# A change to a kernel

A Trainium2 kernel in Tile. Each change is traced through the code before it is run; then its result is given, and at the end why.

## The inputs

From the reference program:

~~~python
D_MODEL = 2048
BATCH = 1
SEQ = 1024
DEPTH = 1
N_MIXERS = 3
EXPAND = 2
D_INNER = EXPAND * D_MODEL
CHUNK = 128
A_GROUPS = 8
A_GROUP_DIM = D_INNER // A_GROUPS
B_GROUPS = 8
B_GROUP_DIM = D_INNER // B_GROUPS
POOL_WINDOWS = (2, 4, 8, 16)
C_GROUPS = len(POOL_WINDOWS)
C_GROUP_DIM = D_INNER // C_GROUPS
EPS = 1e-6
kernel_name = "hybrid_gmlp_fnet_pool_encoder"
_drawn_inputs = setup_inputs
def setup_inputs(seed: int = 0) -> dict:
    key = jax.random.key(seed)
    ks = jax.random.split(key, 20)
    na, nb, nc = _layers_of_kind(0), _layers_of_kind(1), _layers_of_kind(2)
    f32 = jnp.float32
    nrm = lambda k, shape, s: jax.random.normal(k, shape, f32) * s
    din = D_MODEL ** -0.5
    dout = D_INNER ** -0.5
    return {
        "x": jax.random.normal(ks[0], (BATCH, SEQ, D_MODEL), f32),
        "a_norm": 1.0 + nrm(ks[1], (na, D_MODEL), 0.05),
        "a_w_in": nrm(ks[2], (na, D_MODEL, 3 * D_INNER), din),
        "a_v_gain": 1.0 + nrm(ks[3], (na, D_INNER), 0.05),
        "a_w_s": nrm(ks[4], (na, A_GROUPS, CHUNK, CHUNK), 0.5 * CHUNK ** -0.5),
        "a_b_s": 1.0 + nrm(ks[5], (na, A_GROUPS, CHUNK), 0.1),
        "a_w_out": nrm(ks[6], (na, D_INNER, D_MODEL), dout),
        "b_norm": 1.0 + nrm(ks[7], (nb, D_MODEL), 0.05),
        "b_w_in": nrm(ks[8], (nb, D_MODEL, 2 * D_INNER), din),
        "b_w_mix": nrm(ks[9], (nb, B_GROUPS, B_GROUP_DIM, B_GROUP_DIM), B_GROUP_DIM ** -0.5),
        "b_w_out": nrm(ks[10], (nb, D_INNER, D_MODEL), dout),
        "c_norm": 1.0 + nrm(ks[11], (nc, D_MODEL), 0.05),
        "c_w_in": nrm(ks[12], (nc, D_MODEL, 2 * D_INNER), din),
        "c_w_mix": nrm(ks[13], (nc, C_GROUPS, C_GROUP_DIM, C_GROUP_DIM), C_GROUP_DIM ** -0.5),
        "c_scale": 1.0 + nrm(ks[14], (nc, D_INNER), 0.1),
        "c_w_out": nrm(ks[15], (nc, D_INNER, D_MODEL), dout),
        "final_norm": 1.0 + nrm(ks[16], (D_MODEL,), 0.05),
    }
def setup_inputs(seed=0):
    import zlib
    import numpy as np
    out = dict(_drawn_inputs(seed))
    spreads = {}
    factors = {'a_v_gain': 6.355}
    for name, (base, spread) in spreads.items():
        noise = np.random.default_rng([zlib.crc32(name.encode()), seed]).standard_normal(out[name].shape)
        drawn = base * np.exp(spread * noise) if base else spread * noise
        out[name] = __import__('jax').numpy.asarray(drawn.astype(out[name].dtype))
    for name, factor in factors.items():
        out[name] = (out[name] * factor).astype(out[name].dtype)
    return out
~~~

## The kernel

This version passes the check below.

~~~python
from contextlib import ExitStack
import concourse.bass as bass
import concourse.tile as tile
from concourse import mybir
from concourse._compat import with_exitstack
F32 = mybir.dt.float32
F32R = mybir.dt.float32r
AF = mybir.ActivationFunctionType
ALU = mybir.AluOpType
PSUM = bass.MemoryType.PSUM
DRAM = bass.MemoryType.DRAM
P = 128
EPS = 1e-6
A_OF = {1: (11, 1, 22), 2: (21, 1, 22), 3: (11,), 4: (22,), 5: (11, 1, 12), 6: (21, -1, 11), 7: (12, -1, 22)}
B_OF = {1: (11, 1, 22), 2: (11,), 3: (12, -1, 22), 4: (21, -1, 11), 5: (22,), 6: (11, 1, 12), 7: (21, 1, 22)}
IN_ORDER = (1, 2, 5, 4, 3, 7, 6)
FIRST_ORDER = (5, 3, 6, 1, 2, 4, 7)
OUT_ORDER = (3, 5, 2, 4, 1, 7, 6)
TO_C = {1: ((11, 1), (22, 1)), 2: ((21, 1), (22, -1)), 3: ((12, 1), (22, 1)), 4: ((11, 1), (21, 1)),
        5: ((12, 1), (11, -1)), 6: ((22, 1),), 7: ((11, 1),)}
DONE_AFTER = {3: (), 5: (12,), 2: (), 4: (21,), 1: (), 7: (11,), 6: (22,)}
@with_exitstack
def gmlp_kernel(ctx, tc, x, xT, g_in, w_in, gain, wsT, bsT, w_out, fnorm, out):
    nc = tc.nc
    S, D = x.shape
    E = w_out.shape[0]
    NCH = S // P
    HCH = NCH // 2
    HT = S // 2
    G = wsT.shape[0]
    C = E // G
    CB = C // P
    JI = D // P // 4
    JO = E // P // 4
    NV = G // 2
    Q = 32
    AHEAD, LOADS = 2, 3
    main = ctx.enter_context(tc.tile_pool(name="main", bufs=1))
    ps = ctx.enter_context(tc.tile_pool(name="ps", bufs=1, space=PSUM))
    dram = ctx.enter_context(tc.tile_pool(name="dram", bufs=1, space=DRAM))
    SLOTS = {"big": 25, "hl": 6, "sum": 3, "ax": 16}
    def slot(tag, name, dt=F32):
        return main.tile([P, 2, C], dt, tag=tag, name=name, bufs=SLOTS[tag])
    def bank_set(n, name):
        return [ps.tile([P, 2, 512], F32, tag=f"set{n}_{t}", name=f"{name}_{t}") for t in range(2)]
    def const(shape, name):
        return main.tile(shape, F32, tag=name, name=name)
    g_sb = const([P, D // P], "g_sb")
    nc.gpsimd.dma_start(out=g_sb, in_=g_in)
    bs_sb = const([P, G], "bs_sb")
    nc.gpsimd.dma_start(out=bs_sb, in_=bsT)
    mhalf = const([P, NCH], "mhalf")
    nc.gpsimd.memset(mhalf, -0.5)
    ws_sb = const([P, G, P], "ws_sb")
    rv = const([P, NCH], "rv")
    ssv = const([P, NCH, G], "ssv")
    ssv_t = const([P, NCH], "ssv_t")
    ss_t = const([P, NCH], "ss_t")
    rx = [const([P, HCH], f"rx{h}") for h in range(2)]
    m_all = const([P, NCH], "m_all")
    def inv_rms(ss, width, r):
        m = m_all if ss.shape[1] > 1 else main.tile([P, 1], F32, tag="m_inv", name="m_inv", bufs=2)
        nc.vector.tensor_scalar(out=m, in0=ss, scalar1=1.0 / width, scalar2=EPS, op0=ALU.mult, op1=ALU.add)
        nc.gpsimd.tensor_tensor(out=r, in0=m, in1=mhalf[:, : ss.shape[1]], op=ALU.pow)
    def split(raw, hi, lo):
        nc.scalar.activation(out=hi, in_=raw, func=AF.Copy)
        nc.vector.tensor_tensor(out=lo, in0=raw, in1=hi.bitcast(F32), op=ALU.subtract)
    def split_y(raw, hi, lo):
        rv_, hv = [t.rearrange("p u (q m t) -> p (u q) m t", m=HCH, t=Q) if t is raw else
                   t.rearrange("p a b -> p (a b)").rearrange("p (m n t) -> p n m t", m=HCH, t=Q) for t in (raw, hi)]
        nc.scalar.activation(out=hv, in_=rv_, func=AF.Copy)
        rm, hm, lm = rv_.rearrange("p n m t -> p m n t"), hv.rearrange("p n m t -> p m n t"), None
        lm = lo.rearrange("p a b -> p (a b)").rearrange("p (m n t) -> p m n t", m=HCH, t=Q)
        nc.vector.tensor_tensor(out=lm, in0=rm, in1=hm.bitcast(F32), op=ALU.subtract)
    def mm3(acc, ah, al, bh, bl, start, stop, on=False):
        nc.tensor.matmul(out=acc, lhsT=ah, rhs=bh, start=start, stop=False, skip_group_check=on)
        nc.tensor.matmul(out=acc, lhsT=ah, rhs=bl, start=False, stop=False, skip_group_check=on)
        nc.tensor.matmul(out=acc, lhsT=al, rhs=bh, start=False, stop=stop, skip_group_check=on)
    def combine(of, load, tag, name):
        if len(of) == 1:
            return load(of[0])
        a, b = load(of[0]), load(of[2])
        s = slot("sum", name)
        nc.vector.tensor_tensor(out=s, in0=a, in1=b, op=ALU.add if of[1] > 0 else ALU.subtract)
        return s
    strips = [((E + 2 * i * C), (E + (2 * i + 1) * C)) for i in range(NV)]
    strips += [(g * C, 2 * E + g * C) for g in range(G)]
    outs = [(0, C), (2 * C, 3 * C)]
    steps = [("in", s, p, j) for s in range(len(strips)) for p in (IN_ORDER if s else FIRST_ORDER) for j in range(JI)]
    n_in = len(steps)
    steps += [("out", s, p, j) for p in OUT_ORDER for s in range(len(outs)) for j in range(JO)]
    v_dram = [[dram.tile([P, HCH, C], F32, tag=f"v{g}_{h}", name=f"v{g}_{h}") for h in range(2)] for g in range(G)]
    y_dram = [[dram.tile([C, HT], F32, tag=f"y{g}_{h}", name=f"y{g}_{h}") for h in range(2)] for g in range(G)]
    a_dram = {(p, j): [dram.tile([P, 2, HT], F32, tag=f"a{p}_{j}{l}", name=f"a{p}_{j}{l}") for l in "hl"]
              for p in IN_ORDER for j in range(JI)}
    wraw, yraw, wparts, aparts = {}, {}, {}, {}
    hx = {}
    def load_w(step, block, us=None):
        kind, s, p, j = step
        mat, cols, n = (w_in, strips, JI) if kind == "in" else (w_out, outs, JO)
        key = (kind, s, 0 if kind == "in" else p, block, j)
        if key not in wraw or us is not None:
            k = ((block // 10 - 1) * n + j) * 2 * P
            col = cols[s][block % 10 - 1]
            if key not in wraw:
                wraw[key] = slot("big", "w_raw")
            order = "(u p) c -> p u c" if kind == "in" else "(p u) c -> p u c"
            src = mat[k:k + 2 * P, col:col + C].rearrange(order, p=P)
            us = slice(0, 2) if us is None else us
            nc.sync.dma_start(out=wraw[key][:, us], in_=src[:, us])
        return wraw[key]
    def load_y(step, block):
        _, _, p, j = step
        key = (p, block, j)
        if key not in yraw:
            g, b = divmod(((block % 10 - 1) * JO + j) * 2, CB)
            if g == G - 1 and halves_of_y[0] < 2 * G:
                work_all()
            yraw[key] = slot("big", "y_raw")
            nc.gpsimd.dma_start(
                out=yraw[key], in_=y_dram[g][block // 10 - 1][b * P:(b + 2) * P].rearrange("(p u) t -> p u t", p=P))
        return yraw[key]
    def prefetch(i):
        if i >= len(steps):
            return
        kind, s, p, j = step = steps[i]
        for block in B_OF[p][::2]:
            load_w(step, block)
        if kind == "in" and s > 0:
            parts = [slot("big", f"a_{l}", F32R) for l in ("hi", "lo")]
            for t, d in zip(parts, a_dram[p, j]):
                nc.sync.dma_start(out=t.bitcast(F32), in_=d)
            aparts[i] = parts
        if kind == "out" and s == 0:
            for block in A_OF[p][::2]:
                load_y(step, block)
    def feed_x(i):
        step = steps[i]
        of, j = A_OF[step[2]], step[3]
        key = lambda block: ((block % 10 - 1) * JI + j, block // 10 - 1)
        hi, lo = aparts[i] = [slot("ax", f"a_{l}", F32R) for l in ("hi", "lo")]
        g_of = lambda block, u: g_sb[:, key(block)[0] * 2 + u:key(block)[0] * 2 + u + 1]
        raw = hx[key(of[0])]
        if len(of) > 1 and of[0] % 10 != of[2] % 10:
            raw2, hs = hx[key(of[2])], slot("sum", "a_sum")
            for u in range(2):
                nc.scalar.activation(out=hs[:, u], in_=raw2[:, u], func=AF.Copy, scale=g_of(of[2], u))
                nc.vector.scalar_tensor_tensor(
                    out=hs[:, u], in0=raw[:, u], scalar=g_of(of[0], u), in1=hs[:, u], op0=ALU.mult, op1=ALU.add)
                if i == 0:
                    split(hs[:, u], hi[:, u], lo[:, u])
            if i:
                split(hs, hi, lo)
        else:
            if len(of) > 1:
                hs = slot("sum", "a_sum")
                nc.vector.tensor_tensor(
                    out=hs, in0=raw, in1=hx[key(of[2])], op=ALU.add if of[1] > 0 else ALU.subtract)
                raw = hs
            for u in range(2):
                nc.scalar.activation(out=hi[:, u], in_=raw[:, u], func=AF.Copy, scale=g_of(of[0], u))
                nc.vector.scalar_tensor_tensor(
                    out=lo[:, u], in0=raw[:, u], scalar=g_of(of[0], u), in1=hi[:, u].bitcast(F32),
                    op0=ALU.mult, op1=ALU.subtract)
        owed.append(zip((hi, lo), a_dram[step[2], j]))
        while len(owed) > (2 if i < n_first - 1 else 0):
            for t, d in owed.pop(0):
                nc.gpsimd.dma_start(out=d, in_=t.bitcast(F32))
    owed = []
    n_first = len(IN_ORDER) * JI
    def feed(i):
        if i >= len(steps):
            return
        kind, s, p, j = step = steps[i]
        if kind == "in" and s == 0:
            feed_x(i)
        elif kind == "out" and s == 0:
            raw = combine(A_OF[p], lambda b: load_y(step, b), "sum", "a_sum")
            tag = "big" if (p == OUT_ORDER[0] and j >= JO - 4) or (p == OUT_ORDER[-1] and j == JO - 1) else "ax"
            parts = [slot(tag, f"a_{l}", F32R) for l in ("hi", "lo")]
            split_y(raw, *parts)
            aparts[i] = parts
        elif kind == "out":
            aparts[i] = aparts[i - JO]
        raw = combine(B_OF[p], lambda b: load_w(step, b), "sum", "w_sum")
        wparts[i] = [slot("hl", f"w_{l}", F32R) for l in ("hi", "lo")]
        for us in (slice(0, 1), slice(1, 2)) if i == 0 else (slice(0, 2),):
            split(raw[:, us], *[t[:, us] for t in wparts[i]])
    soon, later = [], []
    def work(us=2.3):
        while soon or (later and us > 0):
            cost, what = (soon or later).pop(0)
            us -= cost
            what()
    def work_all():
        while soon or later:
            work(1e9)
    ones = slot("ax", "ones")
    nc.vector.memset(ones, 1.0)
    eye = ones[:, 1, :P]
    nc.gpsimd.affine_select(
        out=eye, in_=ones[:, 0, :P], pattern=[[-1, P]], compare_op=ALU.is_equal, fill=0.0, base=0, channel_multiplier=1)
    order_x = [jj for j in range(JI) for jj in (j, JI + j)]
    sums = {}
    def load_x(jj, h, us=None):
        if (jj, h) not in hx:
            hx[jj, h] = slot("big", "x_t")
        src = xT[jj * 2 * P:(jj + 1) * 2 * P, h * HT:(h + 1) * HT].rearrange("(u p) c -> p u c", p=P)
        us = slice(0, 2) if us is None else us
        nc.sync.dma_start(out=hx[jj, h][:, us], in_=src[:, us])
    def square_x(jj, h):
        sq = slot("ax", "sq_x")
        nc.scalar.activation(out=sq, in_=hx[jj, h], func=AF.Square)
        if h in sums:
            nc.vector.tensor_tensor(out=sums[h], in0=sums[h], in1=sq, op=ALU.add)
        else:
            sums[h] = sq
    def scale_x(h):
        sq = sums[h]
        nc.vector.tensor_tensor(out=sq[:, 0], in0=sq[:, 0], in1=sq[:, 1], op=ALU.add)
        ss_x = bank_set(0, f"ss_x{h}")[0]
        nc.tensor.matmul(out=ss_x[:, 0], lhsT=ones[:, 0, :P], rhs=sq[:, 0], start=True, stop=True)
        dv = sq[:, 1].rearrange("p (b c) -> p b c", c=P)
        nc.vector.tensor_tensor(
            out=dv, in0=ss_x[:, 0].rearrange("p (b c) -> p b c", c=P),
            in1=eye.rearrange("p (a c) -> p a c", a=1).broadcast_to([P, HCH, P]), op=ALU.mult)
        cs = slice(h * HCH, (h + 1) * HCH)
        nc.vector.tensor_reduce(out=ss_t[:, cs], in_=dv, axis=mybir.AxisListType.X, op=ALU.add)
        nc.vector.tensor_scalar(
            out=m_all[:, cs], in0=ss_t[:, cs], scalar1=1.0 / D, scalar2=EPS, op0=ALU.mult, op1=ALU.add)
        nc.gpsimd.tensor_tensor(out=rx[h], in0=m_all[:, cs], in1=mhalf[:, cs], op=ALU.pow)
    def first_step(i):
        if 2 <= i < 10:
            load_x(i - 2, 1)
        if i == 4:
            nc.gpsimd.dma_start(out=ws_sb, in_=wsT.rearrange("g q p -> q g p"))
        if 1 <= i < 17:
            h, n = divmod(i - 1, 8)
            square_x(order_x[n] if h == 0 else n, h)
        if i in (9, 17):
            scale_x(i // 10)
        if i in (10, 20):
            for t in range(2):
                later.append((0, lambda t=t, act=waiting[i // 10]: act(t)))
    waiting = {}
    nc.scalar.activation(out=m_all, in_=mhalf, func=AF.Copy)
    for us in (slice(0, 1), slice(1, 2)):
        load_x(0, 0, us)
        load_x(JI, 0, us)
        load_w(steps[0], B_OF[steps[0][2]][0], us)
    for j in range(1, JI):
        load_x(j, 0)
        load_x(JI + j, 0)
        if j < LOADS:
            prefetch(j)
    def finish_v(g, half, t, c, v, gains):
        if c == 0:
            sqs[0] = slot("ax", "sq_v")
        n = half * HCH + 2 * t + c
        nc.scalar.activation(out=sqs[0][:, c], in_=v[:, c], func=AF.Square, accum_out=ssv[:, n, g:g + 1])
        nc.vector.tensor_tensor(out=v[:, c], in0=v[:, c], in1=gains[:, g % 2], op=ALU.mult)
        if c == 1:
            nc.gpsimd.dma_start(out=v_dram[g][half][:, 2 * t:2 * t + 2], in_=v)
    sqs = {}
    def finish_rv():
        nc.vector.tensor_reduce(out=ssv_t, in_=ssv, axis=mybir.AxisListType.X, op=ALU.add)
        inv_rms(ssv_t, E, rv)
    spatial = {}
    def load_v(g, c):
        h, t = divmod(c, 2)
        spatial["v", c] = slot("ax", "v_raw")
        nc.gpsimd.dma_start(out=spatial["v", c], in_=v_dram[g][h][:, 2 * t:2 * t + 2])
    def prepare_spatial(g, c):
        vr = spatial.pop(("v", c))
        vp = [slot("ax", f"v_{l}", F32R) for l in ("hi", "lo")]
        split(vr, *vp)
        if c % 2 == 0:
            spatial["w"] = slot("ax", "ws_hl", F32R).rearrange("p a (l b) -> p a l b", l=4)
        ws = spatial["w"]
        for u in range(2):
            n = 2 * c + u
            at = 2 * (c % 2) + u
            wh, wl = ws[:, 0, at], ws[:, 1, at]
            nc.scalar.activation(out=wh, in_=ws_sb[:, g], func=AF.Copy, scale=rv[:, n:n + 1])
            nc.vector.scalar_tensor_tensor(
                out=wl, in0=ws_sb[:, g], scalar=rv[:, n:n + 1], in1=wh.bitcast(F32),
                op0=ALU.mult, op1=ALU.subtract)
            spatial[n] = wh, wl, vp[0][:, u], vp[1][:, u]
    def apply_spatial(g, half, n_set, prod):
        banks = bank_set(n_set, f"sv{g}_{half}")
        for m in range(HCH):
            sv = banks[m // 2][:, m % 2]
            wh, wl, vh, vl = spatial[half * HCH + m]
            mm3(sv, wh, wl, vh, vl, True, True)
        for m in range(HCH):
            sv = banks[m // 2][:, m % 2]
            y = prod[m // 2][:, m % 2]
            nc.vector.scalar_tensor_tensor(
                out=y, in0=sv, scalar=bs_sb[:, g:g + 1], in1=y, op0=ALU.add, op1=ALU.mult)
        for m in range(HCH):
            later.append((0.8, lambda m=m: finish_y(g, half, m, prod[m // 2][:, m % 2])))
    def spatial_step(k, g, cs, n_set):
        for c, at in enumerate((0, 1, 4, 6)):
            if k == at:
                load_v(g, c)
        for c, at in enumerate((2, 3, 6, 8)):
            if k == at:
                prepare_spatial(g, c)
        if k in (6, 10):
            work(0)
            half = k // 10
            apply_spatial(g, half, n_set[half], cs[11 + 10 * half])
    yts = {}
    def finish_y(g, half, m, y):
        if m == 0:
            yts[0] = [slot("ax", f"y_t{n}").rearrange("p a (b c) -> p (a b) c", c=P) for n in range(2)]
        yv = y.rearrange("t (n b c) -> t n b c", n=2, c=Q)
        for n in range(2):
            nc.vector.transpose(out=yts[0][n][:, :, m * Q:(m + 1) * Q], in_=yv[:, n])
        if m == HCH - 1:
            yd = y_dram[g][half].rearrange("(n b c) t -> n c b t", n=2, c=Q)
            for n in range(2):
                for q in range(P // Q):
                    nc.gpsimd.dma_start(out=yd[n, :, :, q * P:(q + 1) * P], in_=yts[0][n][q * Q:(q + 1) * Q])
            halves_of_y[0] += 1
    halves_of_y = [0]
    def products(i, banks, fresh, ms=range(4)):
        _, _, p, j = steps[i]
        (ah, al), (bh, bl) = aparts[i], wparts[i]
        last = j == (JI if i < n_in else JO) - 1
        at = [t.rearrange("p a (m c) -> p a m c", c=P) if i < n_in else
              t.rearrange("p a b -> p (a b)").rearrange("p (m a c) -> p a m c", a=2, c=P) for t in (ah, al)]
        for u in range(2):
            for m in ms:
                mm3(banks[m // 2][:, m % 2], at[0][:, u, m], at[1][:, u, m], bh[:, u], bl[:, u],
                    fresh and j == 0 and u == 0, last and u == 1, not fresh)
    def advance(i):
        prefetch(i + LOADS)
        feed(i + AHEAD)
    for i in range(AHEAD):
        feed(i)
    i = 0
    before = None
    for s in range(len(strips)):
        is_v = s < NV
        g = s - NV
        a = (s - 1) % 2
        b = 1 - a
        sets, cs, gains = {}, {}, None
        mixing = g, cs, (b, a)
        if is_v:
            gains = slot("ax", "gain_b")
            load_gains = lambda s=s, gains=gains: nc.gpsimd.dma_start(
                out=gains.rearrange("p a b -> p (a b)"),
                in_=gain[:, 2 * s * C:2 * (s + 1) * C].broadcast_to([P, 2 * C]))
        def act(block, t, src, s=s, g=g, is_v=is_v, cs=cs, gains=gains):
            half, n = block // 10 - 1, block % 10 - 1
            d = cs[block][t]
            for c in range(2):
                at = 2 * t + c
                nc.scalar.activation(
                    out=d[:, c], in_=src[:, c], func=AF.Gelu_apprx_tanh if is_v or n == 0 else AF.Silu,
                    scale=rx[half][:, at:at + 1])
            if is_v:
                for c in range(2):
                    later.append((0.7, lambda c=c: finish_v(2 * s + n, half, t, c, d, gains)))
            elif block in (11, 22):
                u = cs[10 * (half + 1) + 1][t]
                gt = cs[10 * (half + 1) + 2][t]
                soon.append((1.2, lambda: nc.vector.tensor_tensor(out=u, in0=u, in1=gt, op=ALU.mult)))
        def end_of(p, banks, s=s, cs=cs, act=act):
            for t in range(2):
                if s == 0 and p in (5, 1):
                    if t == 0 and p == 5:
                        cs["u"] = [slot("ax", f"u{t}") for t in range(2)]
                    if p == 5:
                        soon.append((0, lambda t=t: nc.scalar.activation(
                            out=cs["u"][t], in_=banks[t], func=AF.Copy, scale=-1.0)))
                    else:
                        soon.append((1.2, lambda t=t: nc.vector.tensor_tensor(
                            out=cs["u"][t], in0=cs["u"][t], in1=banks[t], op=ALU.add)))
                elif p == 1:
                    if t == 0:
                        cs["u"] = [slot("ax", f"u{t}") for t in range(2)]
                    soon.append((0, lambda t=t: nc.scalar.activation(out=cs["u"][t], in_=banks[t], func=AF.Copy)))
                elif p in (2, 5):
                    soon.append((1.2, lambda t=t: nc.vector.tensor_tensor(
                        out=cs["u"][t], in0=cs["u"][t], in1=banks[t], op=ALU.subtract)))
                    if s == 0:
                        soon.append((1.2, lambda t=t: nc.vector.tensor_tensor(
                            out=cs[22][t], in0=cs[22][t], in1=cs["u"][t], op=ALU.add)))
                        waiting[2] = lambda t: act(22, t, cs[22][t])
                elif s == 0 and p == 6:
                    if t == 0:
                        cs[22] = [slot("ax", f"c22_{t}") for t in range(2)]
                    soon.append((0, lambda t=t: nc.scalar.activation(out=cs[22][t], in_=banks[t], func=AF.Copy)))
                elif p in (4, 3):
                    block = 21 if p == 4 else 12
                    if t == 0:
                        cs[block] = [slot("ax", f"c{block}_{t}") for t in range(2)]
                    if s == 0 and p == 3:
                        soon.append((0, lambda t=t: nc.scalar.activation(out=cs[12][t], in_=banks[t], func=AF.Copy)))
                        waiting[1] = lambda t: act(12, t, cs[12][t])
                    else:
                        soon.append((0, lambda t=t, block=block: act(block, t, banks[t])))
                else:
                    block = 11 if p == 7 else 22
                    if t == 0:
                        us = cs["u"]
                        new = s > 0 and p == 7
                        cs[block] = [slot("ax", f"c{block}_{t}") for t in range(2)] if new else us
                    def last(t=t, block=block):
                        nc.vector.tensor_tensor(out=cs[block][t], in0=us[t], in1=banks[t], op=ALU.add)
                        act(block, t, cs[block][t])
                    soon.append((1.2, last))
        for p in IN_ORDER if s else FIRST_ORDER:
            fresh = p in (1, 2, 5)
            if s == 0:
                work(0)
            if fresh:
                sets[p] = bank_set(b if p == (2 if s else 1) else a, f"m{p}")
            chain = sets[{4: 2, 7: 2, 3: 5, 6: 5}.get(p, p)]
            for j in range(JI):
                advance(i)
                if is_v and i % n_first == 6:
                    load_gains()
                if not is_v and p in (7, 6):
                    spatial_step(4 * IN_ORDER.index(p) + j - 20, *mixing)
                elif p == 1 and s > NV:
                    spatial_step(8 + j, *before)
                products(i, chain, fresh)
                if s == 0:
                    first_step(i)
                work(2.3 if s else 1.4)
                i += 1
            end_of(p, chain)
            if p == 2 and s == NV:
                work_all()
                finish_rv()
        before = mixing
    NB = D // C
    xv, ov = [r.rearrange("(h t u p) d -> h t p u d", h=2, t=2, p=P) for r in (x, out)]
    sso = [main.tile([P, HCH, NB], F32, tag=f"sso{h}", name=f"sso{h}") for h in range(2)]
    acc = {}
    fn_b = []
    finished = []
    def init_acc(s, block):
        if (s, block) in acc:
            return
        acc[s, block] = [slot("big", f"o{block}_{t}") for t in range(2)]
        col = outs[s][block % 10 - 1]
        for t in range(2):
            nc.gpsimd.dma_start(out=acc[s, block][t], in_=xv[block // 10 - 1, t, :, :, col:col + C])
    def add_to(s, block, sign, t, banks):
        d = acc[s, block][t]
        nc.vector.tensor_tensor(out=d, in0=d, in1=banks[t], op=ALU.add if sign > 0 else ALU.subtract)
    def squares(s, block, t, cs=(0, 1)):
        n = outs[s][block % 10 - 1] // C
        h = block // 10 - 1
        sq = slot("sum", "sq_o")
        for c in cs:
            nc.scalar.activation(out=sq[:, c], in_=acc[s, block][t][:, c], func=AF.Square,
                                 accum_out=sso[h][:, 2 * t + c, n:n + 1])
    def times_fn(s, block, t, cs=(0, 1)):
        n = outs[s][block % 10 - 1] // C
        for c in cs:
            d = acc[s, block][t][:, c]
            nc.vector.tensor_tensor(out=d, in0=d, in1=fn_b[n // 2][:, n % 2], op=ALU.mult)
    ros, last_block = {}, {}
    def scale_rows(h, m):
        ss = main.tile([P, 1], F32, tag="ss", name="ss", bufs=4)
        ro = main.tile([P, 1], F32, tag="ro", name="ro", bufs=4)
        nc.vector.tensor_reduce(out=ss, in_=sso[h][:, m], axis=mybir.AxisListType.X, op=ALU.add)
        inv_rms(ss, D, ro)
        ros[h, m] = ro
    def finish_rows(h, m):
        ro = ros.pop((h, m))
        for s in range(2):
            for n in range(2):
                block = 10 * (h + 1) + n + 1
                d = acc[s, block][m // 2][:, m % 2]
                if (s, block) == (1, 22):
                    d = last_block[m]
                if n == s:
                    nc.vector.tensor_scalar(out=d, in0=d, scalar1=ro, scalar2=None, op0=ALU.mult)
                else:
                    nc.scalar.activation(out=d, in_=d, func=AF.Copy, scale=ro)
                col = outs[s][n]
                nc.sync.dma_start(out=ov[h, m // 2, :, m % 2, col:col + C], in_=d)
    n_set = a
    for p in OUT_ORDER:
        for s in range(len(outs)):
            n_set ^= 1
            banks = bank_set(n_set, f"o{p}_{s}")
            last = p == OUT_ORDER[-1] and s == 1
            for j in range(JO):
                if j == JO // 2:
                    for block, _ in TO_C[p]:
                        init_acc(s, block)
                    if p == OUT_ORDER[-2] and s == 1:
                        for n in range(2):
                            fn_b.append(slot("ax", f"fn_b{n}"))
                            nc.gpsimd.dma_start(
                                out=fn_b[n].rearrange("p a b -> p (a b)"),
                                in_=fnorm[:, 2 * n * C:2 * (n + 1) * C].broadcast_to([P, 2 * C]))
                        for s_, block in finished:
                            for t in range(2):
                                later.append((1.4, lambda s_=s_, block=block, t=t: times_fn(s_, block, t)))
                    if p == OUT_ORDER[-1] and s == 1:
                        for m in range(HCH):
                            later.append((0.3, lambda m=m: scale_rows(0, m)))
                        for m in range(HCH):
                            later.append((0.9, lambda m=m: finish_rows(0, m)))
                if p == OUT_ORDER[0] and s == 0 and j < 3:
                    spatial_step(8 + j, *before)
                advance(i)
                if not last or j < JO - 2:
                    products(i, banks, True)
                work(2.3 if s == 1 else 0.6 if len(A_OF[p]) > 1 else 1.1)
                i += 1
            if last:
                work_all()
                for m in range(HCH):
                    for ii in (i - 2, i - 1):
                        products(ii, banks, True, (m,))
                    block = DONE_AFTER[p][0]
                    d = acc[s, block][m // 2][:, m % 2]
                    nc.vector.tensor_tensor(out=d, in0=d, in1=banks[m // 2][:, m % 2], op=ALU.add)
                    squares(s, block, m // 2, (m % 2,))
                    if m % 2 == 0:
                        scaled = slot("hl", "o_fn")
                    n = outs[s][block % 10 - 1] // C
                    nc.vector.tensor_tensor(out=scaled[:, m % 2], in0=d, in1=fn_b[n // 2][:, n % 2], op=ALU.mult)
                    last_block[m] = scaled[:, m % 2]
                    scale_rows(1, m)
                    finish_rows(1, m)
                continue
            due = [(1.2, lambda s=s, block=block, sign=sign, t=t, banks=banks: add_to(s, block, sign, t, banks))
                   for t in range(2) for block, sign in TO_C[p]]
            for block in DONE_AFTER[p]:
                finished.append((s, block))
                for t in range(2):
                    due.append((0, lambda s=s, block=block, t=t: squares(s, block, t)))
                    if fn_b:
                        due.append((1.4, lambda s=s, block=block, t=t: times_fn(s, block, t)))
            later[:0] = due
def kernel(**inputs):
    import numpy as _np
    import concourse.bacc as _bacc
    import concourse.tile as _tile
    from concourse import mybir as _mybir
    from concourse.bass_utils import run_bass_kernel_spmd as _run
    x = _np.asarray(inputs["x"])[0]
    d = x.shape[1]
    laid = {
        "x": x,
        "xT": x.T,
        "g_in": _np.asarray(inputs["a_norm"])[0].reshape(d // P, P).T,
        "w_in": _np.asarray(inputs["a_w_in"])[0],
        "gain": _np.asarray(inputs["a_v_gain"]),
        "wsT": _np.asarray(inputs["a_w_s"])[0].transpose(0, 2, 1),
        "bsT": _np.asarray(inputs["a_b_s"])[0].T,
        "w_out": _np.asarray(inputs["a_w_out"])[0],
        "fnorm": _np.asarray(inputs["final_norm"]).reshape(1, d),
    }
    nc = _bacc.Bacc("TRN2", target_bir_lowering=False, num_devices=1)
    arrays, args = {}, []
    for name, a in laid.items():
        a = _np.ascontiguousarray(a)
        arrays[f"in_{name}"] = a
        args.append(nc.dram_tensor(f"in_{name}", a.shape, _mybir.dt.from_np(a.dtype), kind="ExternalInput").ap())
    args.append(nc.dram_tensor("out", x.shape, _mybir.dt.float32, kind="ExternalOutput").ap())
    with _tile.TileContext(nc) as tc:
        gmlp_kernel(tc, *args)
    r = _run(nc, [arrays], core_ids=[0])
    return r.results[0]["out"].reshape(inputs["x"].shape)
~~~

## The check

Each version is built for the chip and then run in the instruction-level simulator with its race detector on. The run must end, and the outputs must be finite and agree with the reference within bounds. A version can fail by a data race, a semaphore race, a deadlock, NaN or inf, wrong values, a read of memory that it has not written, or a refusal by the build. The simulator fills memory that was never written with NaN and refuses most reads of bytes that still belong to an earlier tile. Tile gives a tile its slot at its first write; tiles of one tag take their slots in the order in which the code first writes them, while other ready work may be reordered; a deadlock over slots is found when the kernel is built.

## Change 1, to the kernel above

~~~diff
--- before.py
+++ after.py
@@ -15,6 +15,8 @@
 B_OF = {1: (11, 1, 22), 2: (11,), 3: (12, -1, 22), 4: (21, -1, 11), 5: (22,), 6: (11, 1, 12), 7: (21, 1, 22)}
 IN_ORDER = (1, 2, 5, 4, 3, 7, 6)
 FIRST_ORDER = (5, 3, 6, 1, 2, 4, 7)
+DEEP = (2, 5)
+REST_ORDER = (1, 4, 3, 7, 6)
 OUT_ORDER = (3, 5, 2, 4, 1, 7, 6)
 TO_C = {1: ((11, 1), (22, 1)), 2: ((21, 1), (22, -1)), 3: ((12, 1), (22, 1)), 4: ((11, 1), (21, 1)),
         5: ((12, 1), (11, -1)), 6: ((22, 1),), 7: ((11, 1),)}
@@ -38,7 +40,7 @@
     main = ctx.enter_context(tc.tile_pool(name="main", bufs=1))
     ps = ctx.enter_context(tc.tile_pool(name="ps", bufs=1, space=PSUM))
     dram = ctx.enter_context(tc.tile_pool(name="dram", bufs=1, space=DRAM))
-    SLOTS = {"big": 25, "hl": 6, "sum": 3, "ax": 16}
+    SLOTS = {"big": 21, "hl": 6, "sum": 3, "ax": 20}
     def slot(tag, name, dt=F32):
         return main.tile([P, 2, C], dt, tag=tag, name=name, bufs=SLOTS[tag])
     def bank_set(n, name):
@@ -86,29 +88,38 @@
     strips = [((E + 2 * i * C), (E + (2 * i + 1) * C)) for i in range(NV)]
     strips += [(g * C, 2 * E + g * C) for g in range(G)]
     outs = [(0, C), (2 * C, 3 * C)]
-    steps = [("in", s, p, j) for s in range(len(strips)) for p in (IN_ORDER if s else FIRST_ORDER) for j in range(JI)]
+    HT2 = HT // 2
+    steps = [("in", s, p, j) for s in range(2) for p in (IN_ORDER if s else FIRST_ORDER) for j in range(JI)]
+    for s in range(2, len(strips), 2):
+        steps += [("deep", s, (p, q), j) for p in DEEP for q in IN_ORDER for j in range(JI // 2)]
+        steps += [("in", s + n, p, j) for n in range(2) for p in REST_ORDER for j in range(JI)]
     n_in = len(steps)
     steps += [("out", s, p, j) for p in OUT_ORDER for s in range(len(outs)) for j in range(JO)]
     v_dram = [[dram.tile([P, HCH, C], F32, tag=f"v{g}_{h}", name=f"v{g}_{h}") for h in range(2)] for g in range(G)]
     y_dram = [[dram.tile([C, HT], F32, tag=f"y{g}_{h}", name=f"y{g}_{h}") for h in range(2)] for g in range(G)]
     a_dram = {(p, j): [dram.tile([P, 2, HT], F32, tag=f"a{p}_{j}{l}", name=f"a{p}_{j}{l}") for l in "hl"]
               for p in IN_ORDER for j in range(JI)}
+    d_dram = {(p, q): [dram.tile([P, 2, C], F32, tag=f"d{p}_{q}{l}", name=f"d{p}_{q}{l}") for l in "hl"]
+              for p in DEEP for q in IN_ORDER}
     wraw, yraw, wparts, aparts = {}, {}, {}, {}
     hx = {}
     def load_w(step, block, us=None):
         kind, s, p, j = step
-        mat, cols, n = (w_in, strips, JI) if kind == "in" else (w_out, outs, JO)
-        key = (kind, s, 0 if kind == "in" else p, block, j)
+        mat, cols, n = (w_out, outs, JO) if kind == "out" else (w_in, strips, JI)
+        key = (kind, s, 0 if kind == "in" and not (s > 1 and (p, block) == (6, 11)) else p, block, j)
         if key not in wraw or us is not None:
             k = ((block // 10 - 1) * n + j) * 2 * P
             col = cols[s][block % 10 - 1]
             if key not in wraw:
                 wraw[key] = slot("big", "w_raw")
-            order = "(u p) c -> p u c" if kind == "in" else "(p u) c -> p u c"
+            order = "(p u) c -> p u c" if kind == "out" else "(u p) c -> p u c"
             src = mat[k:k + 2 * P, col:col + C].rearrange(order, p=P)
             us = slice(0, 2) if us is None else us
             nc.sync.dma_start(out=wraw[key][:, us], in_=src[:, us])
         return wraw[key]
+    def load_deep(step, block):
+        _, s, (p, q), j = step
+        return load_w(("deep", s + block % 10 - 1, p, 2 * (block // 10 - 1) + j), 11 if p == 2 else 22)
     def load_y(step, block):
         _, _, p, j = step
         key = (p, block, j)
@@ -124,11 +135,17 @@
         if i >= len(steps):
             return
         kind, s, p, j = step = steps[i]
-        for block in B_OF[p][::2]:
-            load_w(step, block)
-        if kind == "in" and s > 0:
+        if kind == "deep":
+            for block in B_OF[p[1]][::2]:
+                load_deep(step, block)
+        else:
+            for block in B_OF[p][::2]:
+                load_w(step, block)
+        if kind == "deep" and j > 0:
+            aparts[i] = aparts[i - 1]
+        elif kind == "deep" or (kind == "in" and s > 0):
             parts = [slot("big", f"a_{l}", F32R) for l in ("hi", "lo")]
-            for t, d in zip(parts, a_dram[p, j]):
+            for t, d in zip(parts, d_dram[p] if kind == "deep" else a_dram[p, j]):
                 nc.sync.dma_start(out=t.bitcast(F32), in_=d)
             aparts[i] = parts
         if kind == "out" and s == 0:
@@ -182,7 +199,10 @@
             aparts[i] = parts
         elif kind == "out":
             aparts[i] = aparts[i - JO]
-        raw = combine(B_OF[p], lambda b: load_w(step, b), "sum", "w_sum")
+        if kind == "deep":
+            raw = combine(B_OF[p[1]], lambda b: load_deep(step, b), "sum", "w_sum")
+        else:
+            raw = combine(B_OF[p], lambda b: load_w(step, b), "sum", "w_sum")
         wparts[i] = [slot("hl", f"w_{l}", F32R) for l in ("hi", "lo")]
         for us in (slice(0, 1), slice(1, 2)) if i == 0 else (slice(0, 2),):
             split(raw[:, us], *[t[:, us] for t in wparts[i]])
@@ -300,10 +320,10 @@
         for m in range(HCH):
             later.append((0.8, lambda m=m: finish_y(g, half, m, prod[m // 2][:, m % 2])))
     def spatial_step(k, g, cs, n_set):
-        for c, at in enumerate((0, 1, 4, 6)):
+        for c, at in enumerate((0, 1, 4, 5)):
             if k == at:
                 load_v(g, c)
-        for c, at in enumerate((2, 3, 6, 8)):
+        for c, at in enumerate((2, 3, 6, 7)):
             if k == at:
                 prepare_spatial(g, c)
         if k in (6, 10):
@@ -324,6 +344,28 @@
                     nc.gpsimd.dma_start(out=yd[n, :, :, q * P:(q + 1) * P], in_=yts[0][n][q * Q:(q + 1) * Q])
             halves_of_y[0] += 1
     halves_of_y = [0]
+    raws = {}
+    def whole(i):
+        _, _, p, j = steps[i]
+        raws[p, j] = slot("ax", "a_raw")
+        hi, lo = aparts[i]
+        nc.vector.tensor_tensor(out=raws[p, j], in0=hi.bitcast(F32), in1=lo.bitcast(F32), op=ALU.add)
+    def deep_parts(p, q):
+        of = A_OF[q]
+        hi, lo = [slot("ax", f"d_{l}", F32R).rearrange("p a (b c) -> p (a b) c", c=HT2) for l in ("hi", "lo")]
+        def block(b, j):
+            return raws[p, 2 * (b % 10 - 1) + j][:, :, (b // 10 - 1) * HT2:(b // 10) * HT2]
+        if len(of) > 1:
+            both = slot("sum", "d_sum").rearrange("p a (b c) -> p (a b) c", c=HT2)
+            for j in range(2):
+                nc.vector.tensor_tensor(out=both[:, 2 * j:2 * j + 2], in0=block(of[0], j), in1=block(of[2], j),
+                                        op=ALU.add if of[1] > 0 else ALU.subtract)
+            split(both, hi, lo)
+        else:
+            for j in range(2):
+                split(block(of[0], j), hi[:, 2 * j:2 * j + 2], lo[:, 2 * j:2 * j + 2])
+        for t, d in zip((hi, lo), d_dram[p, q]):
+            nc.gpsimd.dma_start(out=d.rearrange("p a (b c) -> p (a b) c", c=HT2), in_=t.bitcast(F32))
     def products(i, banks, fresh, ms=range(4)):
         _, _, p, j = steps[i]
         (ah, al), (bh, bl) = aparts[i], wparts[i]
@@ -334,12 +376,64 @@
             for m in ms:
                 mm3(banks[m // 2][:, m % 2], at[0][:, u, m], at[1][:, u, m], bh[:, u], bl[:, u],
                     fresh and j == 0 and u == 0, last and u == 1, not fresh)
+    def deep_product(i, bank, fresh):
+        j = steps[i][3]
+        (ah, al), (bh, bl) = [[t.rearrange("p a (b c) -> p (a b) c", c=HT2) for t in aparts[i]], wparts[i]]
+        for u in range(2):
+            for m in range(2):
+                t = slice(m * P, (m + 1) * P)
+                mm3(bank[:, m], ah[:, 2 * j + u, t], al[:, 2 * j + u, t], bh[:, u], bl[:, u],
+                    fresh and j == 0 and u == 0, j == 1 and u == 1, not fresh)
+    when = [0.0]
+    for step in steps:
+        when.append(when[-1] + (0.5 if step[0] == "deep" else 1.0))
+    fetched, fed = [LOADS], [AHEAD]
     def advance(i):
-        prefetch(i + LOADS)
+        while fetched[0] < len(steps) and when[fetched[0]] <= when[i] + LOADS:
+            prefetch(fetched[0])
+            fetched[0] += 1
         feed(i + AHEAD)
     for i in range(AHEAD):
         feed(i)
     i = 0
+    deep = {}
+    def deep_stage(s, n_set):
+        nonlocal i
+        tiles = {}
+        for n, p in enumerate(DEEP):
+            for q in IN_ORDER:
+                fresh = q in (1, 2, 5)
+                if fresh:
+                    n_s, t = {(0, 1): (n_set, 0), (0, 2): (n_set, 1), (0, 5): (1 - n_set, 0),
+                              (1, 1): (1 - n_set, 1), (1, 2): (n_set, 0), (1, 5): (n_set, 1)}[n, q]
+                    tiles[q] = ps.tile([P, 2, 512], F32, tag=f"set{n_s}_{t}", name=f"d{p}_{q}")
+                bank = tiles[{4: 2, 7: 2, 3: 5, 6: 5}.get(q, q)]
+                for j in range(JI // 2):
+                    advance(i)
+                    if n == 0 and s > NV:
+                        at = {(1, 0): 8, (1, 1): 9, (2, 0): 10}.get((q, j))
+                        if at:
+                            spatial_step(at, *before)
+                    deep_product(i, bank, fresh)
+                    work(0.1 if j else 0)
+                    i += 1
+                end_deep(p, q, bank)
+            if n == 0 and s == NV:
+                work_all()
+                finish_rv()
+    def end_deep(p, q, bank):
+        if q == 1:
+            deep["u"] = slot("ax", "d_u")
+            soon.append((0, lambda u=deep["u"]: nc.scalar.activation(out=u, in_=bank, func=AF.Copy)))
+        elif q in (2, 5):
+            soon.append((1.2, lambda u=deep["u"]: nc.vector.tensor_tensor(out=u, in0=u, in1=bank, op=ALU.subtract)))
+        elif q in (4, 3):
+            d = deep[p, 21 if q == 4 else 12] = slot("ax", f"d{p}")
+            soon.append((0, lambda: nc.scalar.activation(out=d, in_=bank, func=AF.Copy)))
+        else:
+            u = deep["u"]
+            d = deep[p, 11 if q == 7 else 22] = slot("ax", f"d{p}") if q == 7 else u
+            soon.append((1.2, lambda: nc.vector.tensor_tensor(out=d, in0=u, in1=bank, op=ALU.add)))
     before = None
     for s in range(len(strips)):
         is_v = s < NV
@@ -370,7 +464,25 @@
                 soon.append((1.2, lambda: nc.vector.tensor_tensor(out=u, in0=u, in1=gt, op=ALU.mult)))
         def end_of(p, banks, s=s, cs=cs, act=act):
             for t in range(2):
-                if s == 0 and p in (5, 1):
+                if s > 1:
+                    n = s % 2 + 1
+                    d2, d5 = deep[2, 10 * (t + 1) + n], deep[5, 10 * (t + 1) + n]
+                    if p == 1:
+                        for block, d in ((11, d5), (22, d2)):
+                            c = slot("ax", f"c{block}_{t}")
+                            cs.setdefault(block, []).append(c)
+                            soon.append((1.2, lambda t=t, c=c, d=d: nc.vector.tensor_tensor(
+                                out=c, in0=banks[t], in1=d, op=ALU.subtract)))
+                    else:
+                        block = {4: 21, 3: 12, 7: 11, 6: 22}[p]
+                        if p in (4, 3):
+                            cs.setdefault(block, []).append(d2 if p == 4 else d5)
+                        def add(t=t, block=block):
+                            c = cs[block][t]
+                            nc.vector.tensor_tensor(out=c, in0=c, in1=banks[t], op=ALU.add)
+                            act(block, t, c)
+                        soon.append((1.2, add))
+                elif s == 0 and p in (5, 1):
                     if t == 0 and p == 5:
                         cs["u"] = [slot("ax", f"u{t}") for t in range(2)]
                     if p == 5:
@@ -413,30 +525,37 @@
                         nc.vector.tensor_tensor(out=cs[block][t], in0=us[t], in1=banks[t], op=ALU.add)
                         act(block, t, cs[block][t])
                     soon.append((1.2, last))
-        for p in IN_ORDER if s else FIRST_ORDER:
-            fresh = p in (1, 2, 5)
+        if s > 1 and s % 2 == 0:
+            deep_stage(s, b)
+        for p in FIRST_ORDER if s == 0 else IN_ORDER if s == 1 else REST_ORDER:
+            fresh = p in (1, 2, 5) or (s > 1 and p in (4, 3))
             if s == 0:
                 work(0)
             if fresh:
-                sets[p] = bank_set(b if p == (2 if s else 1) else a, f"m{p}")
-            chain = sets[{4: 2, 7: 2, 3: 5, 6: 5}.get(p, p)]
+                second = (1,) if s == 0 else (2,) if s == 1 else (4,)
+                sets[p] = bank_set(b if p in second else a, f"m{p}")
+            chain = sets[p if fresh else {4: 2, 7: 2, 3: 5, 6: 5}[p] if s < 2 else {7: 4, 6: 3}[p]]
             for j in range(JI):
                 advance(i)
-                if is_v and i % n_first == 6:
+                if is_v and (p, j) == (3, 0):
                     load_gains()
                 if not is_v and p in (7, 6):
-                    spatial_step(4 * IN_ORDER.index(p) + j - 20, *mixing)
-                elif p == 1 and s > NV:
+                    spatial_step(j if p == 7 else 4 + j, *mixing)
+                elif p == 1 and s > NV and s % 2:
                     spatial_step(8 + j, *before)
                 products(i, chain, fresh)
+                if s == 1 and p in DEEP:
+                    whole(i)
                 if s == 0:
                     first_step(i)
                 work(2.3 if s else 1.4)
                 i += 1
             end_of(p, chain)
-            if p == 2 and s == NV:
+            if s == 1 and p in DEEP:
+                for q in IN_ORDER:
+                    later.append((2.3, lambda p=p, q=q: deep_parts(p, q)))
+            if s == 1 and p == 6:
                 work_all()
-                finish_rv()
         before = mixing
     NB = D // C
     xv, ov = [r.rearrange("(h t u p) d -> h t p u d", h=2, t=2, p=P) for r in (x, out)]
@@ -447,7 +566,7 @@
     def init_acc(s, block):
         if (s, block) in acc:
             return
-        acc[s, block] = [slot("big", f"o{block}_{t}") for t in range(2)]
+        acc[s, block] = [slot("ax" if s == 1 and block in (11, 22) else "big", f"o{block}_{t}") for t in range(2)]
         col = outs[s][block % 10 - 1]
         for t in range(2):
             nc.gpsimd.dma_start(out=acc[s, block][t], in_=xv[block // 10 - 1, t, :, :, col:col + C])
~~~

### Trace

1. Hunks in diff order.
- `DEEP` and `REST_ORDER` are new constants.
- `SLOTS` changes "big" from 25 to 21 and "ax" from 16 to 20; the SBUF total stays the same.
- `steps` gains "deep" entries for strips 2 and up; `d_dram` is new DRAM.
- `load_w` changes its key and its matrix choice; `load_deep` is new.
- `prefetch` and `feed` gain deep branches.
- `spatial_step` moves a load from k=6 to 5 and a prepare from 8 to 7.
- `whole`, `deep_parts`, `deep_product`, `deep_stage` and `end_deep` are new, using tags "ax", "sum" and the four `set{n}_{t}` PSUM tags.
- `advance` fetches by `when`.
- `end_of`, the strip loop, the `load_gains` position and `init_acc` (some tiles to "ax") change.

2. Deep operand indices. C=512, JI=4, HT2=256. `raws[p, 2 * (b % 10 - 1) + j]` takes the K chunk, and `(b // 10 - 1) * HT2` the token half. A slot viewed as [P,4,256] is indexed by 2j+u, and `deep_product` reads `ah[:, 2 * j + u, t]` against `bh[:, u]`. `load_deep` puts K chunk 2(r-1)+j under strip s+c-1. Both sides agree, and `load_w` lets "deep" use `w_in` and the "(u p)" order that A has.

3. Do the strip algebra and signs hold? For s>1, p=1 gives c11 = M1 - d5 and c22 = M1 - d2. Then c21 = d2 + M4, c12 = d5 + M3, c11 adds M7 and c22 adds M6. The chains 4→7 and 3→6 accumulate in PSUM, as `{7: 4, 6: 3}` says. Each in-place add into d2 or d5 is queued in `soon` behind the p=1 subtraction that reads it. Values agree with the one-level scheme.

4. PSUM for s=2: a=1, b=0. Deep p=2 uses set0_0, set0_1, set1_0; deep p=5 uses set1_1, set0_0, set0_1. Each tile is two banks, [P,2,512] fp32, with one 512-column output per bank. A group starts only at `fresh and j == 0 and u == 0`, once per bank. The Trainium skill's PSUM page says such a first matmul clears the bits of its whole bank; no second group is open in that bank, so the flags are sound.

5. "big" drops by four slots. Does strip 0, whose "big" tiles are untouched, still fit? Its order is 5,3,6,1,2,4,7, and `when` advances by 1.0 there, so each `advance(i)` still prefetches i+3 and feeds i+2. First writes of "big", in code order:
- setup: x half 0, eight tiles, with W22_0..2 among them: 11.
- i=0: W22_3: 12.
- i=1: W12_0: 13.
- i=2: W12_1, x(0,1): 15.
- i=3: W12_2, x(1,1): 17.
- i=4: W12_3, x(2,1): 19.
- i=5: W11_0, x(3,1): 21.
- i=6: W11_1, x(4,1): 23.
- i=7: W11_2, x(5,1): 25.
- i=8: W11_3, x(6,1); i=9: x(7,1): 28 in all.

6. What can be released along the way? The strip 0 key is ("in", 0, 0, block, j), so a weight tile lives until its last product.
- W22 serves 5, 3, 1, 7: last read is feed(24+j).
- W12 serves 3 and 6: last read is feed(8+j).
- W11 serves 6, 1, 2, 4.
- x(0..3,0) is read by p=1, feed(12+j); x(4..7,0) by p=7, feed(24+j).
- x(0..3,1) is read by p=6 and 2; x(4..7,1) by p=1, 2, 4 and 7.

7. The 22nd tile, W11_1, needs a slot. feed(8) reads W11_0, W12_0, x(0,1) and x(0,0), all resident, and frees W12_0. The 23rd, x(4,1), gets W12_1's slot after feed(9), which has W11_1. The 24th is W11_2. The residents are then 8 of x half 0, 4 of W22, W12_2, W12_3, x(0..4,1) and W11_0, W11_1: 8+4+2+5+2 = 21. No slot is free.

8. Can anything free one? W12_2's last reader is feed(10), through `combine((11, 1, 12))`, which also reads W11_2, the waiting tile. W12_3 needs feed(11) and W11_3, which comes behind W11_2 in the same tag. The only other near candidate is x(0,0), freed by feed(12).

9. Could reordering carry feed(12) ahead? Its x(0,0), x(4,1), W11_0 and W22_0 are all resident. But `feed_x(12)` takes the branch with `hs = slot("sum", "a_sum")`. That first write comes in code order after feed(10)'s `s = slot("sum", name)` for w_sum, whose first write reads W11_2. So feed(12)'s sum tile may not be written before w_sum of step 10. The remaining residents have later readers still, at feed(13) onward, behind the same "sum" order. The circle is W11_2 → slot → W12_2's release or feed(12) → w_sum of step 10 → W11_2.

10. Does the older count explain 25? 28 tiles less the four W12 gives 24 held at i=9 before feed(12) frees x(0,0); 25 slots hold that and 21 do not. The extra "ax" slots do not serve `x_t` or `w_raw`, both taken from "big".

11. Remaining places, briefly. `whole` reads `aparts[i]` in strip 1, filled by `prefetch`. `deep_parts` for both p are drained by `work_all()` after p=6. But prefetch of the first deep step comes before that: with LOADS 3 it runs at strip 1's p=6, j=1, reading `d_dram[2, 1]`. That part was queued after p=2, sixteen steps earlier in a queue served at 2.3 per step. Strip 0 leftovers and strip 1 `finish_v` work share it, so whether every part needed was traced in time is close, yet later than the slot question. The `finish_rv` call at s=4 sits inside the deep stage, ahead of the first `prepare_spatial`, which comes at p=7 of strip 4.

12. Weighing. The algebra, banks and indices of the deep stage hold. The fault met first is in strip 0: the 24th "big" tile cannot get a slot under any order that respects first-write order within the tags. The build should report a deadlock over slots, before any simulation.

Verdict before the run: it deadlocks (chance of passing: 4 in 100).

### Result

The version deadlocked.

~~~text
DeadlockException: Deadlock detected!
Tile w_raw_572 (needed by I-573, InstDMACopy from kernel.py::118) is waiting for a slot of tag 'big' of pool 'main' (bufs=21); all of that tag's slots are held by w_raw_201, w_raw_210, w_raw_216, w_raw_255, w_raw_384, w_raw_433, w_raw_480, w_raw_525, x_t_197, x_t_199, x_t_206, x_t_208, x_t_212, x_t_214, x_t_218, x_t_220, x_t_379, x_t_424, x_t_474, x_t_520, x_t_567.
If the tiles on a line above must be live at the same time, raise bufs= for their tag or give some of them another tag.
  line 692, in kernel: with _tile.TileContext(nc) as tc:
~~~

## Trying a fix

Steps 7 to 9 found it: `w_raw_572` is `W11_2`, and the 21 holders are eight `w_raw` and thirteen `x_t` tiles. A repair must move four long-lived strip 0 tiles into the four slots added to "ax"; x(4..7,0) last until feed(24+j).

~~~diff
--- before.py
+++ after.py
@@ -225,5 +225,5 @@
     def load_x(jj, h, us=None):
         if (jj, h) not in hx:
-            hx[jj, h] = slot("big", "x_t")
+            hx[jj, h] = slot("ax" if h == 0 and jj >= JI else "big", "x_t")
         src = xT[jj * 2 * P:(jj + 1) * 2 * P, h * HT:(h + 1) * HT].rearrange("(u p) c -> p u c", p=P)
         us = slice(0, 2) if us is None else us
~~~

Strip 0 then writes 24 "big" tiles by i=9, three of them after W12_0 to W12_2 are released, so 21 slots hold. "ax" keeps 16 slots beside the four x tiles, as before. Strip 1 peaks at 16 weights plus four A parts. By count "ax" reaches about 19 at k=6 of strip 4, and d_dram is written before its prefetch. The risk is a miscount there or a fault in the unrun deep stage. Chance of passing: 77 in 100.

The patched version passed the check.

The run confirms that the patch cures the slot deadlock and that the whole deep stage passes the check; the patched version was not run on a chip. It keeps all of the change; strip 0 only gives up four "ax" slots. "must move four" is false: by the same count, moving two would also relieve W11_2 and W11_3. "Strip 1 peaks at 16 weights plus four A parts" is false as well: prefetching three steps ahead asks for up to eight A parts beside the 16 weights, so all 21 slots can fill and the later parts wait for the products of earlier steps.

## Why change 1 failed

By the check's description, tiles of one tag are first written in code order, so a full tag is freed only by readers that need no later tile of that tag. W11_2 is the 24th "big" tile: with 25 slots it needed no release at all, while with 21 it needs three and only `feed(8)` and `feed(9)` come without it. Step 9's link through "sum" follows from the same order rule: `feed(12)` cannot write its `a_sum` before the `w_sum` of step 10, which reads W11_2. The message agrees, as all eight `x_t` tiles of half 0 are still among the holders.

On a chip. The build stops while the instructions are being ordered, so no program exists and nothing reaches a chip.

The trace in hindsight. The verdict was right, and steps 7 to 9 decided it. Step 11 miscounts: "sixteen steps earlier" should be seventeen, since p=2 of strip 1 ends at step 35 and the first deep prefetch comes at `advance(53)`, so steps 36 to 52 run between. Its doubt over `d_dram[2, 1]` was left open without counting the queue; the patched version keeps those lines and passes, which settles it for the check. Steps 2 and 3 on the deep indices and signs hold, and so does step 4: the patched version keeps the same PSUM sets.

To carry over. When a change lowers the slot count of a tag, for instance to fund a new stage, replay the unchanged stages in first-write order against the smaller count. For the first tile without a slot, ask whether each resident's last reader needs that tile, directly or through the order of another tag; if every one does, the build deadlocks.
